# A change to a kernel

A Trainium2 kernel in raw Bass. Each change is traced through the code before it is run; then its result is given, and at the end why.

## The inputs

From the reference program:

~~~python
D_MODEL = 1024
BATCH = 1
SEQ = 256
DEPTH = 1
DEC_BATCH = 1
DEC_SEQ = 256
PAST_LEN = 128
N_MOD = 6
D_SGU = D_MODEL
CHUNK = 128
SGU_HEADS = D_SGU // 128
SGU_HEAD_DIM = D_SGU // SGU_HEADS
D_POOL = D_MODEL
POOL_WINDOWS = (2, 4, 8, 16)
POOL_GROUPS = len(POOL_WINDOWS)
POOL_GROUP_DIM = D_POOL // POOL_GROUPS
N_BRANCH = 2
D_IN = 2 * D_SGU + D_POOL + N_BRANCH * D_MODEL
N_GROUPS = 4
EXPERTS_PER_GROUP = 8
N_EXPERTS = N_GROUPS * EXPERTS_PER_GROUP
TOP_K = 2
D_EXPERT = D_MODEL // 2
EXPERT_BLOCK = 128
ALPHA = (2.0 * DEPTH) ** 0.25
BETA = (8.0 * DEPTH) ** -0.25
LN_EPS = 1e-5
kernel_name = "hybrid_sgu_pool_hmoe_encoder"
_drawn_inputs = setup_inputs
def setup_inputs(seed: int = 0) -> dict:
    key = jax.random.key(seed)
    ks = jax.random.split(key, 32)
    def nrm(k, shape, scale):
        return jax.random.normal(k, shape, jnp.float32) * scale
    L, D = DEPTH, D_MODEL
    return {
        "x_prompt": nrm(ks[0], (BATCH, SEQ, D), 1.0),
        "x_sample": nrm(ks[1], (DEC_BATCH, DEC_SEQ, D), 1.0),
        "c_prompt": nrm(ks[2], (BATCH, D), 1.0),
        "c_sample": nrm(ks[3], (DEC_BATCH, D), 1.0),
        "w_mod": nrm(ks[4], (L, D, N_MOD * D), 0.5 * D ** -0.5),
        "b_mod": nrm(ks[5], (L, N_MOD * D), 0.01),
        "w_in": nrm(ks[6], (L, D, D_IN), D ** -0.5),
        "b_in": nrm(ks[7], (L, D_IN), 0.01),
        "w_spatial": nrm(ks[8], (L, SGU_HEADS, CHUNK, CHUNK), CHUNK ** -0.5),
        "b_spatial": 1.0 + nrm(ks[9], (L, SGU_HEADS, CHUNK), 0.1),
        "sgu_g": 1.0 + nrm(ks[10], (L, D_SGU), 0.05),
        "sgu_b": nrm(ks[11], (L, D_SGU), 0.01),
        "w_pool": nrm(ks[12], (L, POOL_GROUPS, POOL_GROUP_DIM, POOL_GROUP_DIM), POOL_GROUP_DIM ** -0.5),
        "pool_scale": 1.0 + nrm(ks[13], (L, D_POOL), 0.05),
        "w_branch_a": nrm(ks[14], (L, D_SGU, D), D_SGU ** -0.5),
        "w_branch_b": nrm(ks[15], (L, D_POOL, D), D_POOL ** -0.5),
        "w_out": nrm(ks[16], (L, D, D), BETA * D ** -0.5),
        "ln1_g": 1.0 + nrm(ks[17], (L, D), 0.05),
        "ln1_b": nrm(ks[18], (L, D), 0.01),
        "w_router_group": nrm(ks[19], (L, D, N_GROUPS), D ** -0.5),
        "b_router_group": nrm(ks[20], (L, N_GROUPS), 0.01),
        "w_router_expert": nrm(ks[21], (L, D, N_EXPERTS), D ** -0.5),
        "b_router_expert": nrm(ks[22], (L, N_EXPERTS), 0.01),
        "w_exp_gate": nrm(ks[23], (L, N_EXPERTS, D, D_EXPERT), D ** -0.5),
        "w_exp_up": nrm(ks[24], (L, N_EXPERTS, D, D_EXPERT), D ** -0.5),
        "w_exp_down": nrm(ks[25], (L, N_EXPERTS, D_EXPERT, D), BETA * D_EXPERT ** -0.5),
        "ln2_g": 1.0 + nrm(ks[26], (L, D), 0.05),
        "ln2_b": nrm(ks[27], (L, D), 0.01),
    }
def setup_inputs(seed=0):
    import zlib
    import numpy as np
    out = dict(_drawn_inputs(seed))
    spreads = {}
    factors = {'b_mod': 8.0,
     'b_in': 8.0,
     'b_spatial': 8.0,
     'sgu_g': 22.994,
     'sgu_b': 64.0,
     'pool_scale': 8.0,
     'ln1_b': 5.219,
     'b_router_group': 57.491,
     'b_router_expert': 51.264,
     'ln2_b': 6.241}
    for name, (base, spread) in spreads.items():
        noise = np.random.default_rng([zlib.crc32(name.encode()), seed]).standard_normal(out[name].shape)
        drawn = base * np.exp(spread * noise) if base else spread * noise
        out[name] = __import__('jax').numpy.asarray(drawn.astype(out[name].dtype))
    for name, factor in factors.items():
        out[name] = (out[name] * factor).astype(out[name].dtype)
    return out
~~~

## The kernel

This version passes the check below. Parts that the changes do not touch are left out, as marked.

~~~python
import concourse.bass as bass
from concourse import mybir
from contextlib import ExitStack
from functools import partial
D = 1024
REQ = 2
SEQ = 256
TOK = REQ * SEQ
KC = D // 128
TILES = TOK // 128
HALF = 64
D_IN = 5 * D
NEXP = 32
# ... lines 14 to 17 left out
CAP = 64
ASSIGN = 2 * TOK
FURTHER = ASSIGN // CAP
LAST_ROW = (NEXP + FURTHER) * CAP
ROUNDS = NEXP + FURTHER + 8
WINDOWS = (2, 4, 8, 16)
ALPHA = 2.0 ** 0.25
EPS = 1e-5
# ... lines 26 to 32 left out
def hybrid_encoder(nc, x_prompt, x_sample, c_prompt, c_sample, w_mod, b_mod, w_in, b_in, w_spatial,
# ... lines 34 to 40 left out
    round_y = nc.dram_tensor("round_y", (ROUNDS * CAP, D), f32).ap()
    ctx = ExitStack()
    with ctx:
        base = (nc.sbuf_base + 63) // 64 * 64
        def at(name, shape, dt, off):
            return nc.alloc_sbuf_tensor_at(name, shape, dt, offset=base + off)
        def sem(name):
            return ctx.enter_context(nc.semaphore(name))
        K = 1024
        SLOT = 48 * K
        R0 = 3 * SLOT
        S0 = R0 + 16 * K
# ... lines 53 to 71 left out
        wo_hi = [[at(f"wo_hi{c}{j}", [128, 2, 512], f32r, o) for j, o in enumerate(places)] for c, places in enumerate((
            [S0 + 9728 + 25088, S0 + 9728 + 29184, 2 * SLOT + 32 * K, 2 * SLOT + 36 * K], [32 * K + 4096 * j for j in range(4)]))]
        wo_lo = [at(f"wo_lo{c}", [128, KC, 512], f32r, SLOT + 16 * K * c) for c in range(2)]
        z_row = [at(f"z_row{i}", [128, D], f32, SLOT + (32 + 4 * i) * K) for i in range(2)]
        squares1 = at("squares1", [128, D], f32, SLOT + 40 * K)
# ... lines 77 to 91 stand in the diff
        wp_raw = at("wp_raw", [128, 4, 2, 256], f32, R0)
        bs_bc = at("bs_bc", [128, 8, 128], f32, R0 + 8 * K)
        res = at("res", [128, TILES, D], f32, R0)
        cst = at("cst", [128, C_END], f32, S0)
# ... lines 96 to 104 left out
        route_w = at("route_w", [128, 2, TILES], f32, S0 + 2432)
# ... lines 106 to 108 left out
        slots = at("slots", [128, CAP], f32, S0 + 2816)
        next_slots = at("next_slots", [128, CAP], f32, S0 + 2048)
        T0 = S0 + 9728
        P0 = T0 + 38912
# ... lines 113 to 120 stand in the diff
        wp_lo = at("wp_lo", [128, 2, 256], f32r, T0 + 6144)
        PADW = SEQ + 16
        zrow = at("zrow", [128, 512], f32, T0 + 4096)
        zpad = [at(f"zpad{i}", [128, REQ, PADW], f32, T0 + 8192 + 2176 * i) for i in range(2)]
# ... lines 125 to 132 left out
        h2_lo = [at(f"h2_lo{i}", [128, KC, 128], f32r, T0 + o) for i, o in enumerate((12288, 16384, 20480, 8192))]
# ... lines 134 to 139 left out
        onehot = at("onehot", [128, 2, TILES, NEXP], f32, T0 + 2432)
        both = at("both", [128, TILES + 1, NEXP], bf16, Q0 + 1760)
# ... lines 142 to 144 left out
        q1 = at("q1", [128, 16, TILES], f32, Q0 + 3680)
# ... lines 146 to 150 left out
        assert Q0 + 3936 + base <= nc.sbuf_usable_end
        x_by_expert = at("x_by_expert", [128, 4, KC, CAP], f32, T0 + 24576)
        x_by_pair = at("x_by_pair", [128, 4, 4, 2, CAP], f32, T0 + 24576)
        x_rows = at("x_rows", [128, 512], f32, S0 + 5632)
# ... lines 155 to 160 stand in the diff
        sel_x = at("sel_x", [128, TILES, 2, CAP], f32r, T0)
        yout = [at(f"yout{i}", [128, 512], f32, o) for i, o in enumerate((T0 + 2048, S0 + 3584, S0 + 5632))]
# ... lines 163 to 175 stand in the diff
        s_x = [sem(f"s_x{r}") for r in range(REQ)]
        s_ws = sem("s_ws")
# ... lines 178 to 193 left out
        s_out = sem("s_out")
# ... lines 195 to 215 left out
        act_sq = sem("act_sq")
# ... lines 217 to 224 left out
        act_res = sem("act_res")
        dve_c = sem("dve_c")
# ... lines 227 to 253 left out
        dve_sel = sem("dve_sel")
        pe_sel = sem("pe_sel")
        act_sel = sem("act_sel")
# ... lines 257 to 259 left out
        e_gu = [sem(f"e_gu{s}") for s in range(3)]
        e_half = sem("e_half")
        e_dn = [sem(f"e_dn{d}") for d in range(2)]
        y_st = [sem(f"y_st{s}") for s in range(3)]
        x_st = sem("x_st")
# ... lines 265 to 280 stand in the diff
        f_m = sem("f_m")
        f_o = sem("f_o")
        pool_f = sem("pool_f")
        block = ctx.enter_context(nc.Block())
# ... lines 285 to 292 left out
        class Chain:
            def __init__(self, e, s):
                self.e, self.s, self.n = e, s, 0
            def did(self, ins):
                ins.then_inc(self.s, 1)
                self.n += 1
                return self.n
            def sync(self):
                self.e.wait_ge(self.s, self.n)
# ... lines 302 to 317 left out
        def columns_of(e, kc):
            if e // 4 % 2 == 0:
                return x_by_expert[:, e % 4, kc, :]
# ... lines 321 to 326 stand in the diff
                if u >= 2:
                    sp.wait_ge(dve_wlo, 4 * (u - 1))
                sp.dma_start(raw[:, u % 2, :, :], unit_source(u)).then_inc(s_w[u % 2], 16)
            def load_mod(m):
                sp.wait_ge(pe_mod, m - 1)
                sp.dma_start(modraw[:, m % 2, :, :], mod_source(m)).then_inc(s_m[m % 2], 16)
            for r, x in enumerate((x_prompt, x_sample)):
                sp.dma_start(xin[:, 2 * r:2 * r + 2, :], x[0, :, :].rearrange("(i p) d -> p i d", p=128)).then_inc(s_x[r], 16)
            for m in range(KC):
                if m == 6:
                    sp.dma_start(raw[:, 0, :, 0:256], unit_source(0)[:, :, 0:256]).then_inc(s_wfirst, 16)
# ... lines 338 to 380 left out
            for e in range(3, NEXP - 2):
                if e == 3:
                    done = sp.value_load(tab[0:1, 1, 1:2], min_val=0, max_val=16)
                    for first, freed, loaded in ((0, gum_half, e_half), (2, m_sem["gum"], e_gu[0])):
                        sp.wait_ge(freed, 1)
                        sp.sem_inc(sp_go, 1)
                        sp.wait_ge(x_sem["gum"], done + 1)
                        sp.sem_inc(sp_go, 1)
                        for tile, w in ((gate_w[0], w_exp_gate), (up_w[0], w_exp_up)):
                            for k in (first, first + 4):
                                sp.dma_start(tile[:, k:k + 2, :], gate_src(w, 3)[:, k:k + 2, :]).then_inc(loaded, 16)
# ... lines 392 to 394 left out
            next_down(29, 1)
# ... lines 396 to 409 stand in the diff
            for i in range(2):
# ... lines 411 to 493 left out
            def store(y, turn, done, rows):
                row = turn * CAP
                pool.dma_start(round_y[bass.ds(row, rows), 0:512], y[0:rows, :]).then_inc(done, 16)
                pool.dma_start(round_y[bass.ds(row, rows), 512:1024], y[64:64 + rows, :]).then_inc(done, 16)
            def turns_of(e):
                more = pool.value_load(tab[0:1, 0, bass.ds(e, 1)], min_val=0, max_val=7)
                first = pool.value_load(tab[0:1, 1, bass.ds(e, 1)], min_val=0, max_val=FURTHER)
                return more, first
            def further_rounds(e, more, first):
                def store_further(r):
                    turn = pool.snap(e + 1 + first + r)
                    pool.wait_ge(x_sem["yo"], first + r + 2)
                    pool.sem_inc(pool_go, 1)
                    store(yout_x, turn, x_st, CAP)
                with pool.If(more > 0):
                    with pool.Fori(0, more) as r:
                        store_further(r)
            round_halves = round_y[:, :].rearrange("t (h n) -> (t h) n", h=2)
            def expert(e, s):
                more, first = turns_of(e)
                if e >= 2:
                    further_rounds(e, more, first)
                pool.wait_ge(m_sem["yo"], e + 1)
                pool.indirect_dma_start(round_halves, bass.IndirectOffsetOnAxis(store_row[:, e:e + 1], 0), yout[s][:, :], None,
                                        bounds_check=2 * LAST_ROW - 1, oob_is_err=False).then_inc(y_st[s], 16)
                if e < 2:
# ... lines 520 to 538 stand in the diff
                pool.tensor_tensor(y_second[i][:, :], y_second[i][:, :], ln2_bc[:, 1, :], ALU.add).then_inc(pool_f, 1)
        @block.tensor
        def _(pe):
            def mm(out, lhsT, rhs, start=True, stop=True):
                return pe.matmul(out, lhsT, rhs, start=start, stop=stop, skip_group_check=True)
            pe.wait_ge(s_param, 80)
            pe.transpose(COL[:, 0:64], prow[0:64, :], ident[0:64, 0:64]).then_inc(pe_pro, 1)
# ... lines 546 to 559 left out
            for i in range(TILES):
# ... lines 561 to 563 left out
                for kc in range(KC):
                    bank = B[2 * (i % 2) + kc // 4]
# ... lines 566 to 800 left out
            def h_transposes(hd, bank, sm):
                pe.sem_inc(pe_go, 1)
                view = hd[CAP:128, :].rearrange("c (p f) -> c f p", f=FC)
                for fc in range(FC):
                    x = pe.transpose(bank[:, CAP * fc:CAP * fc + CAP], view[:, fc, :], ident[CAP:128, CAP:128])
                x.then_inc(sm["htr"], 1)
# ... lines 807 to 814 left out
                    selected_alone(1, B[2], slice(0, 4)).then_inc(m_sem["xs"], 1)
# ... lines 816 to 818 left out
                    selected(sel, B[2], 0).then_inc(m_sem["xs"], 1)
                    selected(sel, B[4], 1).then_inc(m_sem["xs"], 1)
# ... lines 821 to 829 left out
            def pair_begun(n):
                pe.wait_ge(m_sem["sl"], 4 + n // 4)
                pe.wait_ge(m_sem["xt"], 5 + n)
                chunk_selected(2 * (n % 4), range(TILES))
# ... lines 834 to 842 stand in the diff
                pe.wait_ge(e_dn[d], 16 * (e // 2 + 1))
                if e == 0:
# ... lines 845 to 850 stand in the diff
                    x_transposes(x_rows, B[4]).then_inc(m_sem["xtr"], 1)
                down(hid_t, d, B[1], range(FC // 2, FC)).then_inc(m_sem["ym"], 1)
            def gate_up_landed(e):
# ... lines 854 to 856 left out
                pe.wait_ge(e_gu[s], 32 * (e // 3 + 1) + (32 if s == 0 and e >= 3 else 0))
            def main_gate_up(e):
                s = e % 3
                last = e == NEXP - 1
# ... lines 861 to 864 left out
                if e == 0:
                    pe.wait_ge(m_sem["xt"], 1)
                    gate_up(partial(columns_of, e), s, B[0], m_sem, halves=(m_sem["xt"], 2), order=(0, 1, 4, 5, 2, 3, 6, 7), half_done=gum_half)
# ... lines 868 to 878 stand in the diff
                main_transposes(e)
# ... lines 880 to 887 left out
            def rest(e):
                pairs = pairs_selected(e)
# ... lines 890 to 899 stand in the diff
                main_down(e)
# ... lines 901 to 903 left out
            def other_turns_ended(e):
                ahead = pe.value_load(tab[0:1, 1, e:e + 1], min_val=0, max_val=FURTHER)
                pe.wait_ge(x_sem["yo"], ahead + 1)
                pe.sem_inc(pe_go, 1)
            def expert(e):
                more = pe.value_load(tab[0:1, 0, bass.ds(e, 1)], min_val=0, max_val=7)
                parted(pe, f"pe_{e}", more)
                if e > 2:
                    rest(e - 1)
                main_gate_up(e)
                joined_again(pe, f"pe_{e}")
            def turns_of(e):
                more = pe.value_load(tab[0:1, 0, bass.ds(e, 1)], min_val=0, max_val=7)
                first = pe.value_load(tab[0:1, 1, bass.ds(e, 1)], min_val=0, max_val=16)
                return more, first
            def further_selected(turns, chosen, count):
                pe.wait_ge(dve_h2lo, TILES)
                pe.wait_ge(x_sem["yo"], turns + 1)
                pe.wait_ge(chosen, count)
                selected(sel_x, B[6], 0)
                selected(sel_x, B[7], 1).then_inc(x_sem["xs"], 1)
# ... lines 925 to 936 left out
                pe.wait_ge(x_sem["ht"], turns + 1)
# ... lines 938 to 944 left out
            def with_further(e):
# ... lines 946 to 968 left out
                with pe.If(more > 1):
# ... lines 970 to 987 stand in the diff
            for h in range(2):
                selected_alone(0, B[2 + h], slice(2 * h, 2 * h + 2)).then_inc(m_sem["xs"], 1)
# ... lines 990 to 994 left out
            for e in range(2):
# ... lines 996 to 1020 stand in the diff
                    with_further(e)
# ... lines 1022 to 1024 left out
        def _(act):
            def copy(out, in_, scale=1.0):
                return act.activation(out, in_, ACT.Copy, scale=scale)
# ... lines 1028 to 1052 left out
            for kc in H_ORDER:
                if kc == H_ORDER[0]:
                    act.wait_ge(dve_aff, 1)
                    for r in range(REQ):
                        x = act.activation(h_hi[:, kc, SEQ * r:SEQ * r + SEQ], n_t[:, kc, SEQ * r:SEQ * r + SEQ], ACT.Identity,
                                           scale=scale1p[:, kc, r:r + 1], bias=mod_t[:, 0, kc, r:r + 1])
# ... lines 1059 to 1213 left out
                act.wait_ge(m_sem["xs"], count)
                copy(x_rows[:, :], bank[:, :]).then_inc(m_sem["xr"], 1)
            for h in range(2):
                act.wait_ge(m_sem["xs"], h + 1)
# ... lines 1218 to 1227 left out
            def hid_columns(sm, bank, ht, n):
                act.wait_ge(sm["htr"], n + 1)
                copy(ht[:, :, :].rearrange("p f c -> p (f c)"), bank[:, 0:FC * CAP]).then_inc(sm["ht"], 1)
            def pair_columns(n):
                act.wait_ge(m_sem["xs"], 6 + n)
# ... lines 1233 to 1235 left out
            act.sem_inc(x_sem["yo"], 1)
            def turns_of(e):
                more = act.value_load(tab[0:1, 0, bass.ds(e, 1)], min_val=0, max_val=7)
                first = act.value_load(tab[0:1, 1, bass.ds(e, 1)], min_val=0, max_val=FURTHER)
                return more, first
            def further_rows(turns):
                act.wait_ge(x_sem["xs"], turns + 1)
                copy(x_rows_x[0:CAP, :], B[6][0:CAP, :])
                copy(x_rows_x[CAP:128, :], B[7][CAP:128, :]).then_inc(x_sem["xr"], 1)
            def further_round(turns):
                further_rows(turns)
                gate_silu(x_sem, B[4], sg_hid, turns, 1)
                hid_columns(x_sem, B[7], hid_t_x, turns)
            def main_silu(e):
                gate_silu(m_sem, B[0], sg_hid, e, 0)
# ... lines 1251 to 1260 stand in the diff
                more, first = turns_of(e)
                further_rows(first)
                if e > 2:
                    columns_ended(e - 1)
                gate_silu(x_sem, B[4], sg_hid, first, 1)
                hid_columns(x_sem, B[7], hid_t_x, first)
# ... lines 1267 to 1286 left out
            def expert(e):
                more = act.value_load(tab[0:1, 0, bass.ds(e, 1)], min_val=0, max_val=7)
                parted(act, f"act_{e}", more)
                if e > 2:
                    columns_ended(e - 1)
                main_silu(e)
                joined_again(act, f"act_{e}")
            for e in range(2):
                first_experts(e)
            for e in range(2, NEXP):
# ... lines 1297 to 1334 stand in the diff
                    with_further(e)
# ... lines 1336 to 1338 left out
        def _(dve):
            ch = Chain(dve, dve_c)
            def link(ins):
                ch.did(ins)
                ch.sync()
# ... lines 1344 to 1657 left out
            def chosen_rows(out, column):
                return dve.tensor_tensor(out, slots_by_tile(TILES),
                                         slot_of[:, column, :].rearrange("p (i a) -> p i a", a=1).broadcast_to([128, TILES, CAP]), ALU.is_equal)
# ... lines 1661 to 1673 left out
            link(dve.tensor_reduce(q1[:, 14, :], q1[:, 2:6, :].rearrange("p g i -> p i g"), AX.X, ALU.add))
            dve.wait_ge(act_rt, 2 * TILES + 2)
            link(dve.tensor_scalar(q1[:, 15, :], q1[:, 12, :], 1.0, None, ALU.add))
# ... lines 1677 to 1684 stand in the diff
                link(dve.scalar_tensor_tensor(out=further, in0=cnt, scalar=float(CAP * k), in1=further, op0=ALU.is_gt, op1=ALU.add))
# ... lines 1686 to 1710 left out
            def turns_of(e):
                more = dve.value_load(tab[0:1, 0, bass.ds(e, 1)], min_val=0, max_val=7)
                first = dve.value_load(tab[0:1, 1, bass.ds(e, 1)], min_val=0, max_val=16)
                return more, first
# ... lines 1715 to 1727 left out
                dve.wait_ge(x_sem["yo"], turns + 1)
# ... lines 1729 to 1736 left out
                dve.wait_ge(x_sem["yo"], turns + 1)
# ... lines 1738 to 1744 left out
                dve.tensor_tensor(yout_x[:, :], B[5][:, :], yout_x[:, :], ALU.mult).then_inc(x_sem["yo"], 1)
# ... lines 1746 to 1752 left out
                dve.wait_ge(m_sem["xs"], 1 + first)
# ... lines 1754 to 1764 left out
            def gate_rows(e):
                s = e % 3
                if e >= 3:
                    dve.wait_ge(y_st[s], 16 * (e // 3))
                gate_of_slots(yout[s], dve_g, 2 * (e // 3 + 1) + 2 * e, side[:, 0, s:s + 1], side[:, 1, s:s + 1])
# ... lines 1770 to 1772 left out
            def out_rows(e):
                s = e % 3
                dve.wait_ge(m_sem["ym"], e + 1)
                dve.tensor_tensor(yout[s][:, :], B[1][:, :], yout[s][:, :], ALU.mult).then_inc(m_sem["yo"], 1)
            def rows_ended(e):
# ... lines 1778 to 1796 stand in the diff
                if e > 2:
# ... lines 1798 to 1805 left out
                further_out(first)
# ... lines 1807 to 1812 stand in the diff
                    hidden(e)
# ... lines 1814 to 1820 left out
                    chosen_pair(sel, slot_of[:, 2:4, :]).then_inc(m_sem["sl"], 1)
# ... lines 1822 to 1825 left out
                else:
                    dve.tensor_scalar(next_slots[:, :], slots[:, :], float(CAP), None, ALU.add).then_inc(dve_selx, 1)
                    hidden(e)
                    dve.wait_ge(m_sem["yo"], e)
                    gate_rows(e)
                    for half, bank in enumerate((B[2], B[4])):
                        dve.wait_ge(m_sem["xtr"], 4 + half)
                        columns_in(x_by_expert[:, 2:4, 4 * half:4 * half + 4, :], bank).then_inc(m_sem["xt"], 1)
# ... lines 1834 to 1839 left out
            def expert(e):
                more = dve.value_load(tab[0:1, 0, bass.ds(e, 1)], min_val=0, max_val=7)
                further_ahead(e)
# ... lines 1843 to 1848 stand in the diff
                first_experts(e)
# ... lines 1850 to 1921 stand in the diff
                    with_further(e)
# ... lines 1923 to 1963 left out
~~~

## The check

Each version is built for the chip and then run in the instruction-level simulator with its race detector on. The run must end, and the outputs must be finite and agree with the reference within bounds. A version can fail by a data race, a semaphore race, a deadlock, NaN or inf, wrong values, a read of memory that it has not written, or a refusal by the build. The simulator fills memory that was never written with NaN and refuses most reads of bytes that still belong to an earlier tile. The race detector takes semaphore waits and drains, with what follows from them, as order. Queue order serves between TensorE's matmuls and transposes, except in the row-tile case below; on another engine it does not order a compute instruction's write after an earlier compute instruction's read, whatever the distance. It also counts as data races, when nothing orders them, two engines on one PSUM bank and 32-partition quadrant, reads included; two matmuls from different row tiles of one tiling mode into one bank and quadrant; and two Pool instructions in which different Q7 cores both read or both write the same 16 partitions, the cores being counted from each operand's start partition. A wait on an engine's compute instruction covers its earlier compute instructions. Most reads of SBUF or PSUM bytes last written under another tensor's name are refused, padding included.

## Change 1, to the kernel above

~~~diff
--- before.py
+++ after.py
@@ -77,15 +77,13 @@
         gate1_bc = at("gate1_bc", [128, D], f32, S0 + 9728 + 8192)
         shift2_bc = at("shift2_bc", [128, D], f32, 2 * SLOT + 40 * K)
         scale2_bc = at("scale2_bc", [128, D], f32, 2 * SLOT + 44 * K)
-        ln2_bc = at("ln2_bc", [128, 2, D], f32, 2 * SLOT)
+        last_t = [at(f"last_t{j}", [128, TILES, 128], f32, 2 * SLOT + 2048 * j) for j in range(2)]
         y_first = [at(f"y_first{i}", [128, D], f32, 2 * SLOT + (8 + 4 * i) * K) for i in range(TILES)]
         y_second = [at(f"y_second{i}", [128, D], f32, 2 * SLOT + (24 + 4 * i) * K) for i in range(TILES)]
-        is_last = at("is_last", [128, TILES, CAP], f32, 8 * K)
-        scaling = at("scaling", [128, 2, 2, 128], f32, 10 * K)
-        sel_last = at("sel_last", [128, TILES, 2, CAP], f32, 12 * K)
-        last_t = at("last_t", [128, TILES, 128], f32, 14 * K)
-        squares = at("squares", [128, D], f32, 0)
+        ln2_bc = at("ln2_bc", [128, 2, D], f32, 0)
+        squares = at("squares", [128, 2, 512], f32, 8 * K)
         fin = at("fin", [128, 9, TILES], f32, S0 + 3200)
+        row_sum = at("row_sum", [128, 2], f32, S0 + 3360)
         eps_col = at("eps_col", [128, 1], f32, S0 + 3392)
         h32 = at("h32", [128, KC, TOK], f32, 0)
         n_t = at("n_t", [128, KC, TOK], f32, R0)
@@ -113,8 +111,8 @@
         store_row = at("store_row", [128, NEXP], u32, P0)
         n0 = at("n0", [128, NEXP], f32, P0 + 128)
         side = at("side", [128, 2, 4], f32, P0 + 256)
-        w_last = at("w_last", [128, TILES], f32, P0 + 288)
-        assert P0 + 304 + base <= nc.sbuf_usable_end
+        w_last = at("w_last", [128, 2, TILES], f32, P0 + 288)
+        assert P0 + 320 + base <= nc.sbuf_usable_end
         gate2_half = [at(f"gate2_half{r}", [128, 512], f32, o) for r, o in enumerate((T0 + 6144, S0 + 7680))]
         ws_t = at("ws_t", [128, 8, 128], f32, T0)
         wp_hi = at("wp_hi", [128, 2, 256], f32r, T0 + 4096)
@@ -155,6 +153,7 @@
         hid_t = at("hid_t", [128, FC, CAP], f32, S0 + 512)
         sel = at("sel", [128, TILES, 2, CAP], f32r, T0 + 32768)
         sel_group = at("sel_group", [128, TILES, 4, CAP], f32r, T0 + 32768)
+        sel_last = [at(f"sel_last{j}", [128, TILES, 2, CAP], f32, T0 + 32768 + 2048 * j) for j in range(2)]
         slot_of = at("slot_of", [128, NEXP, TILES], f32, S0 + 1536)
         hid_t_x = at("hid_t_x", [128, FC, CAP], f32, T0)
         sg_hid = at("sg_hid", [128, DE], f32, T0 + 36864)
@@ -163,13 +162,15 @@
         x_rows_x = at("x_rows_x", [128, 512], f32, T0)
         x_t_x = at("x_t_x", [128, 2, 4, CAP], f32, T0)
         yout_x = at("yout_x", [128, 512], f32, T0 + 4096)
-        B = [ctx.enter_context(nc.psum_tensor(f"bank{i}", [128, 512], f32)) for i in range(8)]
+        banks = ctx.enter_context(nc.psum_tensor("banks", [128, 8, 512], f32))
+        B = [banks[:, i, :] for i in range(8)]
         Z = B[0:2]
         TR = B[2:4]
         MX = B[4:6]
         MOD = B[6]
         COL = B[7]
         COLS = (B[7], B[3], B[2], B[1])
+        SUMS = ((6, 7), (4, 5), (2, 3), (0, 1))
         ident = cst[:, C_ID:C_ID + 128]
         ones = cst[:, C_ONE:C_ONE + 128]
         s_param = sem("s_param")
@@ -265,16 +266,19 @@
         m_sem = {n: sem("e_" + n) for n in ("sl", "xs", "xr", "xtr", "xt", "gum", "silu", "hid", "htr", "ht", "ym", "yo")}
         x_sem = {n: sem("x_" + n) for n in ("sl", "xs", "xr", "xtr", "xt", "gum", "silu", "hid", "htr", "ht", "ym", "yo")}
         dve_selx = sem("dve_selx")
-        f_g = [sem(f"f_g{i}") for i in range(TILES)]
+        f_second = [sem(f"f_second{i}") for i in range(TILES)]
+        f_first = [sem(f"f_first{i}") for i in range(TILES)]
         gum_half = sem("gum_half")
         sp_go = sem("sp_go")
         pe_go = sem("pe_go")
         pool_go = sem("pool_go")
         dve_g = sem("dve_g")
         dve_gx = sem("dve_gx")
-        f_s = sem("f_s")
+        f_open = sem("f_open")
+        f_base = sem("f_base")
+        f_rows = sem("f_rows")
+        f_sums = sem("f_sums")
         f_z = sem("f_z")
-        f_h = sem("f_h")
         f_x = sem("f_x")
         f_nb = sem("f_nb")
         f_u = sem("f_u")
@@ -321,6 +325,12 @@
             return x_by_pair[:, kc // 2, e % 4, kc % 2, :]
         def pairs_selected(e):
             return {2: (0, 1), 3: (2, 3)}.get(e, (e,) if 4 <= e < NEXP - 4 else ())
+        def both_halves(i):
+            return banks[:, SUMS[i][0]:SUMS[i][1] + 1, :]
+        def hidden_bank(e):
+            return B[1] if e == NEXP - 1 else B[3]
+        def halves(row):
+            return row.rearrange("p (c n) -> p c n", c=2)
         @block.sync
         def _(sp):
             def load_unit(u):
@@ -396,14 +406,16 @@
             for e in (30, 31):
                 next_gate_up(e, e % 3)
                 next_down(e, e % 2)
-            for i, written, count in ((0, pool_f, 1), (2, f_o, 2), (1, pool_f, 2)):
+            for i, written, count in ((0, pool_f, 1), (1, pool_f, 2), (2, f_o, 1)):
                 sp.wait_ge(written, count)
                 for r, y in enumerate((y_prompt, y_sample)):
                     sp.dma_start(y[0, HALF * i:HALF * i + HALF, :], y_second[i][HALF * r:HALF * r + HALF, :]).then_inc(s_out, 16)
-            sp.wait_ge(f_o, 4)
             last = TILES - 1
-            sp.dma_start(y_prompt[0, HALF * last:HALF * last + HALF, :], y_second[last][0:HALF, :]).then_inc(s_out, 16)
-            sp.wait_ge(s_out, 32 * TILES)
+            for c in range(2):
+                sp.wait_ge(f_o, 2 + c)
+                part = slice(512 * c, 512 * c + 512)
+                sp.dma_start(y_prompt[0, HALF * last:HALF * last + HALF, part], y_second[last][0:HALF, part]).then_inc(s_out, 16)
+            sp.wait_ge(s_out, 32 * TILES + 32)
         @block.gpsimd
         def _(pool):
             ch = Chain(pool, pool_c)
@@ -520,19 +532,19 @@
                     further_rounds(e, more, first)
             for e in range(NEXP - 2):
                 expert(e, e % 3)
-            last_turns = turns_of(NEXP - 1)
+            for e in (NEXP - 2, NEXP - 1):
+                further_rounds(e, *turns_of(e))
             allx = pool.value_load(tab[0:1, 1, NEXP:NEXP + 1], min_val=0, max_val=FURTHER)
-            expert(30, 0)
-            further_rounds(NEXP - 1, *last_turns)
-            for k, uses in enumerate((11, 10, 10)):
-                pool.wait_ge(y_st[k], 16 * uses)
+            for k in range(3):
+                pool.wait_ge(y_st[k], 16 * 10)
             pool.wait_ge(x_st, 32 * allx + 16)
             pool.sem_inc(pool_go, 1)
+            pool.wait_ge(e_gu[1], 32 * 11)
             for i in range(TILES):
-                for j, y in enumerate((y_second, y_first)):
-                    pool.indirect_dma_start(y[i][:, :], None, round_y[0:LAST_ROW, :],
+                for j, (y, landed) in enumerate(((y_second[i], f_second[i]), (y_first[i], f_first[i]))):
+                    pool.indirect_dma_start(y[:, :], None, round_y[0:LAST_ROW, :],
                                             bass.IndirectOffsetOnAxis(pos_y[:, 1 - j, i:i + 1], 0),
-                                            bounds_check=LAST_ROW - 1, oob_is_err=False).then_inc(f_g[i], 16)
+                                            bounds_check=LAST_ROW - 1, oob_is_err=False).then_inc(landed, 16)
             pool.wait_ge(s_ln2, 32)
             for i in range(2):
                 pool.wait_ge(f_m, i + 1)
@@ -834,9 +846,25 @@
                 chunk_selected(2 * (n % 4) + 1, range(2))
             def pair_ended(n):
                 chunk_selected(2 * (n % 4) + 1, range(2, TILES)).then_inc(m_sem["xs"], 1)
+            def last_transposes():
+                pe.wait_ge(dve_sel, 2 * TILES)
+                for j, bank in enumerate((B[2], B[1])):
+                    if j == 1:
+                        pe.wait_ge(m_sem["yo"], NEXP - 3)
+                    for i in range(TILES):
+                        x = pe.transpose(bank[:, 128 * i:128 * i + 128], sel_last[j][:, i, :, :].rearrange("p a c -> p (a c)"), ident)
+                    x.then_inc(pe_sel, 1)
+            def opened(places):
+                for b in places:
+                    x = mm(B[b][:, :], h2_lo[0][:, 0, :], h2_lo[0][:, 0:4, :].rearrange("p k n -> p (k n)"))
+                x.then_inc(f_open, 1)
             def main_transposes(e):
+                if e == NEXP - 3:
+                    last_transposes()
                 pe.wait_ge(m_sem["hid"], e + 1)
-                h_transposes(sg_hid, B[3], m_sem)
+                if e == NEXP - 1:
+                    pe.wait_ge(m_sem["yo"], e)
+                h_transposes(sg_hid, hidden_bank(e), m_sem)
             def main_down(e):
                 d = e % 2
                 pe.wait_ge(m_sem["ht"], e + 1)
@@ -845,6 +873,8 @@
                     pe.wait_ge(act_rt, 2 * TILES + 1)
                 else:
                     pe.wait_ge(m_sem["yo"], e)
+                if e == NEXP - 3:
+                    pe.wait_ge(act_sel, 2)
                 down(hid_t, d, B[1], range(FC // 2))
                 if e == 1:
                     pe.wait_ge(m_sem["xr"], 5)
@@ -868,11 +898,6 @@
                 else:
                     pe.wait_ge(m_sem["xt"], 3 if e == 1 else 5 + 4 * (e // 4))
                     gate_up(partial(columns_of, e), s, B[0], m_sem, halves=(e_gu[s], 32 * (e // 3 + 1)) if last else None)
-                if last:
-                    pe.wait_ge(dve_sel, 6)
-                    for i in range(TILES):
-                        x = pe.transpose(B[2][:, 128 * i:128 * i + 128], sel_last[:, i, :, :].rearrange("p a c -> p (a c)"), ident)
-                    x.then_inc(pe_sel, 1)
             def first_experts(e):
                 main_gate_up(e)
                 select_next(e)
@@ -890,10 +915,8 @@
                 for n in pairs[0:1]:
                     pair_begun(n)
                 if e == NEXP - 2:
-                    pe.wait_ge(act_res, 1)
                     other_turns_ended(NEXP - 1)
-                    residual(1, 1)
-                    residual(3, 1)
+                    opened((6, 7, 4, 5, 2))
                 main_transposes(e)
                 for n in pairs[0:1]:
                     pair_ended(n)
@@ -970,18 +993,17 @@
                     with pe.Fori(1, more) as r:
                         further_round(e, pe.snap(first + r))
                 if e == NEXP - 1:
-                    pe.wait_ge(act_res, 1)
                     other_turns_ended(NEXP)
-                    residual(1, 1)
-                    residual(3, 1)
-            sums = ((B[6], B[7]), (B[2], B[4]), (B[0], B[3]), (B[1], B[5]))
-            def residual(i, c):
-                mm(sums[i][c][:, :], ident, res[:, i, 512 * c:512 * c + 512], start=True, stop=False)
-            def last_rows(i):
+                    opened((6, 7, 4, 5, 2))
+            def last_rows(j, i):
                 for c in range(2):
                     rows = slice(CAP * c, CAP * c + CAP)
-                    x = mm(sums[i][c][:, :], last_t[rows, i, :], yout[1][rows, :], start=False, stop=True)
-                x.then_inc(f_z, 1)
+                    x = mm(B[SUMS[i][c]][:, :], last_t[j][rows, i, :], yout[j][rows, :], start=False, stop=(j == 1))
+                return x
+            def last_sums(i):
+                for j in range(2):
+                    x = mm(B[1][:, i:i + 1], last_t[j][:, i, :], row_sum[:, j:j + 1], start=(j == 0), stop=(j == 1))
+                return x
             pe.wait_ge(act_h2, TILES)
             mm(B[0][:, 0:256], ident, cst[:, 0:256])
             pe.wait_ge(m_sem["sl"], 1)
@@ -996,25 +1018,30 @@
                 first_experts(e)
             for e in range(2, NEXP):
                 expert(e)
-            other_turns_ended(NEXP)
-            residual(0, 0)
-            residual(0, 1)
+            pe.wait_ge(m_sem["ht"], NEXP - 1)
+            opened((3,))
+            pe.wait_ge(f_base, 1)
+            last_rows(0, 0)
             main_transposes(NEXP - 1)
+            opened((0,))
             main_down(NEXP - 1)
-            pe.wait_ge(act_sel, 1)
+            pe.wait_ge(f_base, 2)
+            last_rows(0, 1)
             pe.wait_ge(m_sem["yo"], NEXP)
-            last_rows(0)
-            residual(1, 0)
-            last_rows(1)
-            for i in (2, 3):
-                residual(i, 0)
-                if i == 2:
-                    residual(i, 1)
-                pe.wait_ge(f_g[i], 32)
-                for j, y in enumerate((y_first, y_second)):
-                    for c in range(2):
-                        mm(sums[i][c][:, :], scaling[:, j, i - 2, :], y[i][:, 512 * c:512 * c + 512], start=False, stop=False)
-                last_rows(i)
+            last_rows(1, 0).then_inc(f_z, 1)
+            pe.wait_ge(f_rows, 2)
+            for i in range(TILES):
+                x = last_sums(i)
+            x.then_inc(f_sums, 1)
+            last_rows(1, 1).then_inc(f_z, 1)
+            pe.wait_ge(f_base, 3)
+            last_rows(0, 2)
+            last_rows(1, 2).then_inc(f_z, 1)
+            pe.wait_ge(f_x, 1)
+            opened((1,))
+            pe.wait_ge(f_base, 5)
+            last_rows(0, 3)
+            last_rows(1, 3).then_inc(f_z, 1)
             pe.br("pe_end")
             for e in range(2, NEXP):
                 with nc.body(f"pe_{e}_further", parent=parted_at[f"pe_{e}"], valid_engines=[pe.engine]):
@@ -1251,10 +1278,12 @@
                 if e == NEXP - 1:
                     for j, row in enumerate((ln2_g, ln2_b)):
                         act.dma_start(ln2_bc[:, j, :], row[0, :].partition_broadcast(128)).then_inc(s_ln2, 16)
-                    act.wait_ge(pe_sel, 1)
-                    copy(last_t[:, :, :].rearrange("p i n -> p (i n)"), B[2][:, :]).then_inc(act_sel, 1)
             def columns_ended(e):
-                hid_columns(m_sem, B[3], hid_t, e)
+                if e == NEXP - 3:
+                    for j, bank in enumerate((B[2], B[1])):
+                        act.wait_ge(pe_sel, j + 1)
+                        copy(last_t[j][:, :, :].rearrange("p i n -> p (i n)"), bank[:, :]).then_inc(act_sel, 1)
+                hid_columns(m_sem, hidden_bank(e), hid_t, e)
                 for n in pairs_selected(e):
                     pair_columns(n)
             def with_further(e):
@@ -1297,38 +1326,32 @@
                 expert(e)
             columns_ended(NEXP - 1)
             act.activation(fin[:, 4, 0:1], eps_col[:, :], ACT.Sqrt).then_inc(act_sq, 1)
-            def second_scaled(i):
-                act.wait_ge(f_g[i], 32)
-                copy(y_second[i][:, :], y_second[i][:, :], scale=route_w[:, 1, i:i + 1]).then_inc(f_s, 1)
-            def summed(i):
+            def row_sums(j):
+                act.wait_ge(m_sem["yo"], NEXP - 1 + j)
+                act.activation(squares[:, j, :], yout[j][:, :], ACT.Identity, accum_out=row_sum[:, j:j + 1]).then_inc(f_rows, 1)
+            def deviation(i):
+                act.wait_ge(f_x, i // 3 + 1)
                 act.wait_ge(f_z, i + 1)
-                for c in range(2):
-                    act.activation(y_first[i][:, 512 * c:512 * c + 512], sums[i][c][:, :], ACT.Identity,
-                                   accum_out=fin[:, c, i:i + 1]).then_inc(f_h, 1)
-            def deviation(i):
-                act.wait_ge(f_x, i + 1)
-                act.activation(squares[:, :], y_first[i][:, :], ACT.Square, bias=fin[:, 2, i:i + 1], accum_out=fin[:, 3, i:i + 1]).then_inc(act_sq, 1)
+                act.activation(squares[:, :, :], both_halves(i), ACT.Square, bias=fin[:, 8, i:i + 1], accum_out=fin[:, 3, i:i + 1]).then_inc(act_sq, 1)
                 act.wait_ge(act_sq, 4 * TILES + 4 + 2 * i)
                 act.activation(fin[:, 4, i:i + 1], fin[:, 3, i:i + 1], ACT.Sqrt, bias=eps_col[:, :], scale=1.0 / D).then_inc(act_sq, 1)
-            sums = ((B[6], B[7]), (B[2], B[4]), (B[0], B[3]), (B[1], B[5]))
-            def normed(i):
+            def scaled(i):
+                act.wait_ge(f_u, i + 1)
                 act.wait_ge(f_nb, 1)
-                for c in range(2):
-                    act.activation(sums[i][c][:, :], y_first[i][:, 512 * c:512 * c + 512], ACT.Identity,
-                                   scale=fin[:, 6, i:i + 1], bias=fin[:, 8, i:i + 1]).then_inc(f_u, 1)
-            second_scaled(0)
-            second_scaled(1)
+                copy(y_second[i][:, :], y_first[i][:, :], scale=fin[:, 6, i:i + 1]).then_inc(f_m, 1)
+            row_sums(0)
+            row_sums(1)
             deviation(0)
             deviation(1)
-            summed(2)
-            normed(0)
             deviation(2)
-            normed(1)
-            summed(3)
+            scaled(0)
             deviation(3)
-            act.wait_ge(f_o, 4)
+            scaled(1)
             last = TILES - 1
-            act.dma_start(y_sample[0, HALF * last:HALF * last + HALF, :], y_second[last][HALF:128, :]).then_inc(s_out, 16)
+            for c in range(2):
+                act.wait_ge(f_o, 2 + c)
+                part = slice(512 * c, 512 * c + 512)
+                act.dma_start(y_sample[0, HALF * last:HALF * last + HALF, part], y_second[last][HALF:128, part]).then_inc(s_out, 16)
             act.br("act_end")
             for e in range(2, NEXP):
                 with nc.body(f"act_{e}_further", parent=parted_at[f"act_{e}"], valid_engines=[act.engine]):
@@ -1677,8 +1700,11 @@
             link(dve.tensor_tensor(q1[:, 14, :], q1[:, 14, :], q1[:, 15, :], ALU.mult))
             link(dve.reciprocal(route_w[:, 0, :], q1[:, 14, :]))
             link(dve.tensor_tensor(route_w[:, 1, :], route_w[:, 0, :], q1[:, 12, :], ALU.mult))
-            link(dve.tensor_tensor(q1[:, 6:8, :], route_w[:, :, :], onehot[:, :, :, NEXP - 1], ALU.mult))
-            ch.did(dve.tensor_tensor(w_last[:, :], q1[:, 6, :], q1[:, 7, :], ALU.add))
+            for j in range(2):
+                ch.did(dve.tensor_tensor(q1[:, 6 + 2 * j:8 + 2 * j, :], route_w[:, :, :], onehot[:, :, :, NEXP - 2 + j], ALU.mult))
+            ch.sync()
+            for j in range(2):
+                ch.did(dve.tensor_tensor(w_last[:, j, :], q1[:, 6 + 2 * j, :], q1[:, 7 + 2 * j, :], ALU.add))
             further, upto, earlier = rounds[:, 0, :], rounds[:, 1, :], rounds[:, 2, :]
             link(dve.tensor_scalar(further, cnt, float(CAP), None, ALU.is_gt))
             for k in range(2, TOK // CAP):
@@ -1778,19 +1804,38 @@
                 gate_rows(e)
                 out_rows(e)
                 next_group(e)
-                if e == NEXP - 2:
+                if e == NEXP - 5:
                     chosen_last()
                 dve.wait_ge(m_sem["yo"], e + 1)
                 if e % 3 == 2 and e + 1 < NEXP:
                     sides(e + 1)
             def chosen_last():
-                chosen_rows(is_last[:, :, :], NEXP - 1).then_inc(dve_sel, 1)
-                dve.wait_ge(dve_sel, 1)
-                dve.tensor_tensor(sel_last[:, :, :, :], is_last[:, :, :].rearrange("p i (a c) -> p i a c", a=1).broadcast_to([128, TILES, 2, CAP]),
-                                  w_last[:, :].rearrange("p (i a c) -> p i a c", a=1, c=1).broadcast_to([128, TILES, 2, CAP]), ALU.mult).then_inc(dve_sel, 1)
+                dve.wait_ge(m_sem["xs"], 33)
                 for j in range(2):
-                    for i in (2, 3):
-                        dve.tensor_scalar(scaling[:, j, i - 2, :], ident, route_w[:, j, i:i + 1], None, ALU.mult).then_inc(dve_sel, 1)
+                    for i in range(TILES):
+                        e = NEXP - 2 + j
+                        dve.tensor_scalar(sel_last[j][:, i, :, :], slots[:, :].rearrange("p (a c) -> p a c", a=1).broadcast_to([128, 2, CAP]),
+                                          slot_of[:, e, i:i + 1], w_last[:, j, i:i + 1], ALU.is_equal, ALU.mult).then_inc(dve_sel, 1)
+            def second_added(i):
+                dve.wait_ge(f_second[i], 16)
+                link(dve.scalar_tensor_tensor(out=y_second[i][:, :], in0=y_second[i][:, :], scalar=route_w[:, 1, i:i + 1], in1=res[:, i, :],
+                                              op0=ALU.mult, op1=ALU.add))
+            def based(i):
+                dve.wait_ge(f_first[i], 16)
+                dve.scalar_tensor_tensor(out=both_halves(i), in0=halves(y_first[i][:, :]), scalar=route_w[:, 0, i:i + 1],
+                                         in1=halves(y_second[i][:, :]), op0=ALU.mult, op1=ALU.add, accum_out=fin[:, 0, i:i + 1]).then_inc(f_base, 1)
+            def based_half(i, c):
+                part = slice(512 * c, 512 * c + 512)
+                dve.wait_ge(f_first[i], 16)
+                dve.scalar_tensor_tensor(out=B[SUMS[i][c]][:, :], in0=y_first[i][:, part], scalar=route_w[:, 0, i:i + 1],
+                                         in1=y_second[i][:, part], op0=ALU.mult, op1=ALU.add, accum_out=fin[:, c, i:i + 1]).then_inc(f_base, 1)
+            def first_bases():
+                gate_rows(NEXP - 1)
+                dve.wait_ge(act_res, 1)
+                second_added(0)
+                dve.wait_ge(f_open, 1)
+                based(0)
+                second_added(1)
             def with_further(e):
                 more, first = turns_of(e)
                 further_columns(first)
@@ -1807,6 +1852,8 @@
                 with dve.If(more > 1):
                     with dve.Fori(1, more) as r:
                         further_round(e, dve.snap(first + r))
+                if e == NEXP - 1:
+                    first_bases()
                 hidden(e)
             def first_experts(e):
                 if e == 0:
@@ -1843,6 +1890,8 @@
                 parted(dve, f"dve_{e}", more)
                 if e > 2:
                     rows_ended(e - 1)
+                if e == NEXP - 1:
+                    first_bases()
                 hidden(e)
                 joined_again(dve, f"dve_{e}")
             for e in range(2):
@@ -1850,72 +1899,59 @@
             dve.wait_ge(m_sem["yo"], 2)
             for e in range(2, NEXP):
                 expert(e)
-            sums = ((B[6], B[7]), (B[2], B[4]), (B[0], B[3]), (B[1], B[5]))
-            def joined(i):
-                dve.wait_ge(f_g[i], 32)
-                dve.wait_ge(f_s, i + 1)
-                ch.did(dve.scalar_tensor_tensor(out=y_first[i][:, :], in0=y_first[i][:, :], scalar=route_w[:, 0, i:i + 1], in1=y_second[i][:, :],
-                                                 op0=ALU.mult, op1=ALU.add))
-            def summed(i):
+            def means():
+                dve.wait_ge(f_base, TILES)
+                link(dve.tensor_scalar(fin[:, 2, :], fin[:, 0, :], -1.0 / D, None, ALU.mult))
+                dve.wait_ge(f_sums, 1)
+                dve.scalar_tensor_tensor(out=fin[:, 8, :], in0=B[1][:, 0:TILES], scalar=-1.0 / D, in1=fin[:, 2, :],
+                                         op0=ALU.mult, op1=ALU.add).then_inc(f_x, 1)
+            def last_mean():
+                dve.wait_ge(f_base, TILES + 1)
+                dve.wait_ge(f_x, 1)
+                dve.scalar_tensor_tensor(out=fin[:, 8, 3:4], in0=fin[:, 1, 3:4], scalar=-1.0 / D, in1=fin[:, 8, 3:4],
+                                         op0=ALU.mult, op1=ALU.add).then_inc(f_x, 1)
+            def centred_gain(i, out):
+                dve.wait_ge(f_x, i // 3 + 1)
                 dve.wait_ge(f_z, i + 1)
-                ch.sync()
-                for c in range(2):
-                    part = y_first[i][:, 512 * c:512 * c + 512]
-                    ch.did(dve.scalar_tensor_tensor(out=part, in0=sums[i][c][:, :], scalar=1.0, in1=part, op0=ALU.mult, op1=ALU.add,
-                                                    accum_out=fin[:, c, i:i + 1]))
-                ch.sync()
-                mean(i)
-            def mean(i):
-                dve.tensor_scalar(fin[:, 2, i:i + 1], fin[:, 0, i:i + 1], fin[:, 1, i:i + 1], -1.0 / D, ALU.add, ALU.mult).then_inc(f_x, 1)
-            def inverses():
-                var, inv, tmp = fin[:, 5, 0:2], fin[:, 6, 0:2], fin[:, 7, 0:2]
-                dve.wait_ge(act_sq, 4 * TILES + 7)
-                ch.did(dve.tensor_scalar(var, fin[:, 3, 0:2], -0.5 / D, -0.5 * EPS, ALU.mult, ALU.add))
-                link(dve.reciprocal(inv, fin[:, 4, 0:2]))
+                dve.wait_ge(act_sq, 4 * TILES + 4 + 2 * i)
+                return dve.scalar_tensor_tensor(out=out, in0=both_halves(i), scalar=fin[:, 8, i:i + 1], in1=halves(ln2_bc[:, 0, :]),
+                                                op0=ALU.add, op1=ALU.mult)
+            def inverses(first):
+                pair = slice(first, first + 2)
+                var, inv, tmp = fin[:, 5, pair], fin[:, 6, pair], fin[:, 7, pair]
+                dve.wait_ge(act_sq, 4 * TILES + 7 + 2 * first)
+                ch.did(dve.tensor_scalar(var, fin[:, 3, pair], -0.5 / D, -0.5 * EPS, ALU.mult, ALU.add))
+                link(dve.reciprocal(inv, fin[:, 4, pair]))
                 link(dve.tensor_tensor(tmp, inv, inv, ALU.mult))
                 link(dve.tensor_tensor(tmp, tmp, var, ALU.mult))
-                link(dve.scalar_tensor_tensor(out=inv, in0=tmp, scalar=1.5, in1=inv, op0=ALU.add, op1=ALU.mult))
-                dve.tensor_tensor(fin[:, 8, 0:2], fin[:, 2, 0:2], inv, ALU.mult).then_inc(f_nb, 1)
-            def inverse(i):
-                var, inv, tmp = fin[:, 5, i:i + 1], fin[:, 6, i:i + 1], fin[:, 7, i:i + 1]
-                dve.wait_ge(act_sq, 4 * TILES + 5 + 2 * i)
-                ch.did(dve.tensor_scalar(var, fin[:, 3, i:i + 1], -0.5 / D, -0.5 * EPS, ALU.mult, ALU.add))
-                link(dve.reciprocal(inv, fin[:, 4, i:i + 1]))
-                link(dve.tensor_scalar(tmp, inv, inv, var, ALU.mult, ALU.mult))
-                ch.did(dve.tensor_scalar(inv, tmp, 1.5, inv, ALU.add, ALU.mult))
-                ch.sync()
-            def gain(i):
-                for c in range(2):
-                    dve.wait_ge(f_u, 2 * i + c + 1)
-                    x = dve.tensor_tensor(y_second[i][:, 512 * c:512 * c + 512], sums[i][c][:, :], ln2_bc[:, 0, 512 * c:512 * c + 512], ALU.mult)
-                x.then_inc(f_m, 1)
-            def centred_gain(i):
-                dve.wait_ge(f_h, 2 * (i - 1))
-                mean(i)
-                dve.wait_ge(f_x, i + 1)
-                for c in range(2):
-                    ch.did(dve.scalar_tensor_tensor(out=sums[i][c][:, :], in0=sums[i][c][:, :], scalar=fin[:, 2, i:i + 1],
-                                                    in1=ln2_bc[:, 0, 512 * c:512 * c + 512], op0=ALU.add, op1=ALU.mult))
-            def scaled_bias(i):
-                for c in range(2):
-                    dve.scalar_tensor_tensor(out=y_second[i][:, 512 * c:512 * c + 512], in0=sums[i][c][:, :], scalar=fin[:, 6, i:i + 1],
-                                             in1=ln2_bc[:, 1, 512 * c:512 * c + 512], op0=ALU.mult, op1=ALU.add).then_inc(f_o, 1)
-            gate_rows(NEXP - 1)
+                dve.scalar_tensor_tensor(out=inv, in0=tmp, scalar=1.5, in1=inv, op0=ALU.add, op1=ALU.mult).then_inc(f_nb, 1)
+            dve.wait_ge(f_open, 2)
+            based(1)
+            second_added(2)
+            based(2)
+            second_added(3)
             out_rows(NEXP - 1)
-            joined(0)
-            summed(0)
-            joined(1)
-            summed(1)
-            inverses()
+            dve.wait_ge(f_open, 3)
+            based_half(3, 0)
+            means()
             dve.wait_ge(s_ln2, 32)
-            centred_gain(2)
-            gain(0)
-            inverse(2)
-            scaled_bias(2)
-            gain(1)
-            centred_gain(3)
-            inverse(3)
-            scaled_bias(3)
+            centred_gain(0, halves(y_first[0][:, :])).then_inc(f_u, 1)
+            dve.wait_ge(f_open, 4)
+            based_half(3, 1)
+            last_mean()
+            centred_gain(1, halves(y_first[1][:, :])).then_inc(f_u, 1)
+            inverses(0)
+            ch.did(centred_gain(2, both_halves(2)))
+            ch.did(centred_gain(3, both_halves(3)))
+            inverses(2)
+            dve.wait_ge(f_nb, 2)
+            ch.sync()
+            dve.scalar_tensor_tensor(out=halves(y_second[2][:, :]), in0=both_halves(2), scalar=fin[:, 6, 2:3], in1=halves(ln2_bc[:, 1, :]),
+                                     op0=ALU.mult, op1=ALU.add).then_inc(f_o, 1)
+            for c in range(2):
+                part = slice(512 * c, 512 * c + 512)
+                dve.scalar_tensor_tensor(out=y_second[3][:, part], in0=B[SUMS[3][c]][:, :], scalar=fin[:, 6, 3:4], in1=ln2_bc[:, 1, part],
+                                         op0=ALU.mult, op1=ALU.add).then_inc(f_o, 1)
             dve.br("dve_end")
             for e in range(2, NEXP):
                 with nc.body(f"dve_{e}_further", parent=parted_at[f"dve_{e}"], valid_engines=[dve.engine]):
~~~

### Trace

1. Hunks in order.
- SBUF: `last_t[j]` at 2·SLOT+2048j; `ln2_bc` to 0; `squares` [128,2,512] at 8K; new `row_sum` at S0+3360; `w_last` doubled; `sel_last[j]` at T0+32768+2048j.
- PSUM: one tensor `banks`; `SUMS` = (6,7),(4,5),(2,3),(0,1).
- Semaphores: `f_second`, `f_first`, `f_open`, `f_base`, `f_rows`, `f_sums`.
- Helpers `both_halves`, `hidden_bank` (B[1] for e=31).
- SP: tile 3 stored in halves; `s_out` total.
- Pool: no main stores for 30 and 31, only `further_rounds`; gathers after `e_gu[1]`.
- PE: `last_transposes` (B[2], B[1]) at e=29; `opened`; `residual` removed; `last_rows(j, i)`, `last_sums`; new tail.
- ACT: `last_t` copies in `columns_ended(29)`; `row_sums`, `deviation` from PSUM, `scaled`.
- DVE: `w_last`, `chosen_last` at e=27, `based`, `first_bases`, new tail.

2. Space. `fin` ends at S0+3200+144=3344; `row_sum` takes 3360..3368, below `eps_col` at 3392. `sel_last` covers T0+32768..36864 and ends where `sg_hid` begins. `last_t` covers 2·SLOT..+4096, below `y_first[0]` at +8K. No overlap among these.

3. Counts. `s_out`: SP 6+2 DMAs, ACT 2, so 160 = 32·4+32. `y_st`: experts 0..29, ten per slot, 160. `f_o`: tile 2 gives 1, tile 3 halves give 2 and 3, as SP and ACT expect. `act_sq`: base 18, dummy Sqrt 19, Square(i) 20+2i, Sqrt(i) 21+2i; `inverses(0)` needs 23, `inverses(2)` 27 = Sqrt(3). `f_base`: based(0..2) give 1..3, the halves 4 and 5. `dve_sel` 8 = 2·TILES; the passing code's waits at 1 and 6 imply no earlier increments.

4. Does `sel_last` overwrite `sel_group` under a reader? `pair_ended(n)` brings `xs` to 6+n (`pair_columns` waits `6 + n`); the last pair is n=27, giving 33, the value `chosen_last` waits for. No printed line calls `next_group` later on these bytes; its body is left out. `last_transposes` waits `dve_sel` 8. Closed.

5. `last_transposes` into B[2] and B[1]. B[2]'s last reader is `pair_columns(27)`; it runs inside `rest(29)`, after `main_gate_up(29)` waited `xt` ≥ 5+4·7=33, the count from pair 27. B[1] waits `yo` ≥ 29, `out_rows(28)`. `main_down(29)` waits `act_sel` 2 before reusing B[1]. `last_t` lies in slot 2, last used by expert 29; the copy waits `pe_sel`, which follows gate/up 29 on PE. Ordered.

6. `ln2_bc` at 0 and `squares` at 8K lie in slot 0, expert 30's. The DMA is issued in `main_silu(31)`, after `columns_ended(30)` waited `htr` ≥ 31, later on PE than gate/up 30. The gathers into 2·SLOT+8K.. wait `e_gu[1]` ≥ 352, expert 31's load; the SP lines gating that load (`next_gate_up`) are left out.

7. `opened` reads `h2_lo[0]` at T0+12288 (4096 bytes). Printed tensors there: `zpad[1]` ends at T0+12544 and belongs to an earlier phase; `x_by_expert` starts at 24576, `gate2_half[0]` ends at 8192. `further_selected` waits `dve_h2lo`, so `h2_lo` stays live in the expert phase. Both operands are f32r, output 128×512 fp32: one bank. Omitted allocations are not judged.

8. `opened((6,7,4,5,2))` in `rest(30)`: `other_turns_ended(31)` covers further rounds; B[2]'s ACT read is covered by `act_sel` 2. Increment 1 of `f_open` gates `based(0)`. `opened((3,))` waits `ht` ≥ 31, ACT's read of B[3] for e=30. `opened((0,))` follows the `hid` ≥ 32 wait, so B[0]'s readers are done.

9. Is `f_open` ambiguous? `based(1)` (B[4],B[5]) waits 2; `based(2)` (B[2],B[3]) is covered by the same 2; `based_half(3,0)` waits 3, `based_half(3,1)` 4. All increments come from PE matmuls, which complete in program order per the Trainium skill, "TensorE: Matmul & The Clock Gate". When expert 31 has further rounds, `with_further`, which has its own `opened((6, 7, 4, 5, 2))`, may or may not open twice; lines of it are left out.

10. Written-bits. The Trainium skill, "PSUM — Partial Sum Buffer": VectorE writes leave the bits alone, and a matmul without the first flag adds where they are set. `opened` sets all bits, `based` overwrites the data, `last_rows` adds with `start=False`. Sound for banks 6,7,4,5,2,3,0. B[1] is reopened after `f_x` ≥ 1 (means has read it), before `based_half(3,1)`.

11. `last_sums`: `start=(j == 0)` on column i clears the bank's bits, but each column's pair j=0,1 is adjacent, and earlier columns keep their data. It follows `yo` ≥ 32, so `out_rows(31)` has read B[1]. `last_t[j]` holds the selection in both 64-row halves, so the K=128 product sums both halves of `row_sum`. Values: mean = fin0 + sums, plus fin1 for tile 3 in `last_mean`. `means` reads `fin[:,0,:]` after `f_base` ≥ 4. Correct.

12. Row tiles. `last_rows` uses rows 0:64 always into `SUMS[i][0]` and 64:128 into `SUMS[i][1]`, so one bank sees one row tile. `h_transposes` for 31 writes B[1] from rows 64:128, and `last_rows(·,3)` c=1 also writes B[1] from rows 64:128: the same tile. B[3] likewise. What `down` issues into B[1] is left out, but the `ht` wait precedes it and `yo` follows. Further-round lines on B[4]..B[7] are ordered by `other_turns_ended`.

13. `last_rows(0,0)` reads `yout[0]` (expert 30): `f_base` ≥ 1 comes after `out_rows(30)` on DVE and covers it. `gate_rows(31)` now runs in `first_bases`, writing `yout[1]` after `y_st[1]` ≥ 160. The e=31 transposes into B[1] wait `yo` ≥ 31. Closed.

14. Two engines on a bank in the tail. `deviation(i)` waits `f_z` i+1; `centred_gain(i)` waits Square(i); PE does not touch tile i after its `f_z` increment. Tile 3: `based_half(3,0)` on B[0] precedes `f_base` 5; `deviation(3)` waits `f_x` 2, `f_z` 4. `centred_gain(0)` overwrites `y_first[0]`, read by `based(0)`: `f_z` 1 follows PE's `f_base` ≥ 2 wait. For tile 1, `f_z` 2 likewise. `y_second[2]`, `[3]` writes follow `ch.sync()` on later DVE instructions, covering `based`.

15. `squares` on ACT. `row_sums` write disjoint halves; Square(0) waits `f_x` 1, after `f_sums`, after `f_rows` 2. Square(1) follows the wait on Square(0). `row_sums` write slot-0 bytes also covered by `yo` ≥ 31. `fin[:,2]`, `fin[:,6]` reads are linked; `scaled` waits `f_nb` 1.

16. Cycle test. `first_bases` precedes `hidden(31)` and needs the gathers, needing `e_gu[1]` and stores to 29, none depending on `hid` 32. `based(2)` precedes `out_rows(31)` with no need of `ym`. DVE order: means, centred_gain(0), `f_open` 4 (needs `f_base` 3, `f_x` 1), `last_mean`, centred_gain(1) needs Square(1). ACT `scaled(0)` needs `inverses(0)`, needing Sqrt(1), already issued; `deviation(3)` comes after, then centred_gain(3). No cycle.

17. Weighing. No printed line gives a fault. The riskiest new accesses are the gathers over slot 2 and `opened` reading `h2_lo[0]`; the accumulation onto DVE data is closed by `opened` with the `f_open`/`f_base` waits. The forecast is a pass, with a data race the likeliest alternative.

Verdict before the run: it passes the check (chance of passing: 62 in 100).

### Result

The version passed the check.

## Why change 1 passed

A near version failed with a data race:

~~~text
PsumBankConflict: PSUM bank conflict (core 0): DVE READ(banks) and the earlier PE WRITE(banks) both use PSUM bank 1, partitions 0-31, and nothing orders them: the earlier instruction is PE instruction #3366 and engine DVE is only synchronized with PE instructions through #3358.
Prior Instruction I-7339 :  PE Matmult out=[dt.float32@banks_set+515:[[4096, 128], [1, 1]]] in=[dt.float32@row_sum_113_set+1:[[2, 128], [1, 1]], dt.float32@last_t1_101_set+384:[[512, 128], [1, 128]]] start_tensor_calc=False stop_tensor_calc=True tile_size=(128, 128) tile_position=(0, 0)  update:S[f_sums]++1
[cut]
~~~

From that version to this one (the hunks that bear on the fault; 8 others are left out):

~~~diff
--- before.py
+++ after.py
@@ -1021,18 +1026,18 @@
             opened((0,))
             main_down(NEXP - 1)
-            opened((3,))
+            pe.wait_ge(f_base, 2)
+            last_rows(0, 1)
             pe.wait_ge(m_sem["yo"], NEXP)
             last_rows(1, 0).then_inc(f_z, 1)
             pe.wait_ge(f_rows, 2)
-            last_sums(0)
-            last_sums(1).then_inc(f_sums, 1)
-            pe.wait_ge(f_base, 2)
-            last_rows(0, 1)
+            for i in range(TILES):
+                x = last_sums(i)
+            x.then_inc(f_sums, 1)
             last_rows(1, 1).then_inc(f_z, 1)
-            last_sums(2)
-            last_sums(3).then_inc(f_sums, 1)
             pe.wait_ge(f_base, 3)
             last_rows(0, 2)
             last_rows(1, 2).then_inc(f_z, 1)
+            pe.wait_ge(f_x, 1)
+            opened((1,))
             pe.wait_ge(f_base, 5)
             last_rows(0, 3)
@@ -1895,18 +1900,17 @@
             for e in range(2, NEXP):
                 expert(e)
-            def base_mean(i, c):
-                dve.wait_ge(f_base, 5 if c else i + 1)
-                if c:
-                    ch.did(dve.tensor_scalar(fin[:, 2, i:i + 1], fin[:, 0, i:i + 1], fin[:, 1, i:i + 1], -1.0 / D, ALU.add, ALU.mult))
-                else:
-                    ch.did(dve.tensor_scalar(fin[:, 2, i:i + 1], fin[:, 0, i:i + 1], -1.0 / D, None, ALU.mult))
-            def means(first):
-                pair = slice(first, first + 2)
-                dve.wait_ge(f_sums, first // 2 + 1)
-                ch.sync()
-                dve.scalar_tensor_tensor(out=fin[:, 8, pair], in0=B[1][:, pair], scalar=-1.0 / D, in1=fin[:, 2, pair],
+            def means():
+                dve.wait_ge(f_base, TILES)
+                link(dve.tensor_scalar(fin[:, 2, :], fin[:, 0, :], -1.0 / D, None, ALU.mult))
+                dve.wait_ge(f_sums, 1)
+                dve.scalar_tensor_tensor(out=fin[:, 8, :], in0=B[1][:, 0:TILES], scalar=-1.0 / D, in1=fin[:, 2, :],
+                                         op0=ALU.mult, op1=ALU.add).then_inc(f_x, 1)
+            def last_mean():
+                dve.wait_ge(f_base, TILES + 1)
+                dve.wait_ge(f_x, 1)
+                dve.scalar_tensor_tensor(out=fin[:, 8, 3:4], in0=fin[:, 1, 3:4], scalar=-1.0 / D, in1=fin[:, 8, 3:4],
                                          op0=ALU.mult, op1=ALU.add).then_inc(f_x, 1)
             def centred_gain(i, out):
-                dve.wait_ge(f_x, i // 2 + 1)
+                dve.wait_ge(f_x, i // 3 + 1)
                 dve.wait_ge(f_z, i + 1)
                 dve.wait_ge(act_sq, 4 * TILES + 4 + 2 * i)
@@ -1922,20 +1926,18 @@
                 link(dve.tensor_tensor(tmp, tmp, var, ALU.mult))
                 dve.scalar_tensor_tensor(out=inv, in0=tmp, scalar=1.5, in1=inv, op0=ALU.add, op1=ALU.mult).then_inc(f_nb, 1)
+            dve.wait_ge(f_open, 2)
             based(1)
             second_added(2)
-            dve.wait_ge(f_open, 2)
             based(2)
             second_added(3)
-            for i in range(3):
-                base_mean(i, 0)
             out_rows(NEXP - 1)
             dve.wait_ge(f_open, 3)
             based_half(3, 0)
-            means(0)
+            means()
             dve.wait_ge(s_ln2, 32)
             centred_gain(0, halves(y_first[0][:, :])).then_inc(f_u, 1)
+            dve.wait_ge(f_open, 4)
             based_half(3, 1)
-            base_mean(3, 1)
-            means(2)
+            last_mean()
             centred_gain(1, halves(y_first[1][:, :])).then_inc(f_u, 1)
             inverses(0)
~~~

The tightest place is bank 1 in the tail. It takes the transposes of `hidden_bank(NEXP - 1)`, the down product, the `last_sums` columns and the second half of tile 3.

The rule comes from the check and from the Trainium skill, "PSUM — Partial Sum Buffer". Two engines may not touch one bank and 32-partition quadrant unordered, even on different columns. The message agrees.

In the near version `last_sums(1).then_inc(f_sums, 1)` released `means(0)`, which read `B[1][:, pair]` after `f_sums` ≥ 1. PE then went on to `last_sums(2)` and `last_sums(3)` in the same bank, with no wait on that read.

The message names I-7339 at `banks_set+515`, which is 512+3, so bank 1, column 3. Its operands are `last_t1` at +384 (3·128) and `row_sum` at +1, and it increments `f_sums`. This is the j=1 matmul of `last_sums(3)`. The DVE reader is cut from the message and is likely `means(0)`, which is synchronized only through #3358 while the write is #3366.

Here all four columns are written before the single `x.then_inc(f_sums, 1)`, and `means` reads `B[1][:, 0:TILES]` after `dve.wait_ge(f_sums, 1)`. PE returns to the bank only after `pe.wait_ge(f_x, 1)`, with `opened((1,))`. DVE writes it only after `dve.wait_ge(f_open, 4)`. The version was not run on a chip.

The trace in hindsight. Steps 10 and 11 covered the real risk: `last_sums` follows `yo` ≥ 32, and B[1] is reopened after `f_x` ≥ 1. Step 11 did not quote `dve.wait_ge(f_sums, 1)`, the line that orders the read in `means`. Step 17 ranked the gathers and `h2_lo[0]` above bank 1.

One sentence of step 4 does not hold as written: the printed `next_group(e)` in `rows_ended` runs again for experts 28 to 30, after `chosen_last()`, and only its left-out body can show that it spares these bytes.

Steps 4 (`next_group`), 6 (`next_gate_up`), 7 (omitted allocations), 9 (`with_further`) and 12 (`down`) rested on left-out lines, and the base of 18 in step 3 was inferred from the waits. The pass settles the doubts on the gathers and `h2_lo[0]` for the simulator. The doubt in step 9 is settled only if these inputs gave expert 31 further rounds, which no message shows.

To carry over. When a change packs several small matmul results into columns of one PSUM bank and another engine reads them, check that the reader's wait covers the last PE write to that bank, not only the columns it reads. Check also that the next PE write to the bank waits for the read.
